# A change to a kernel

A Trainium2 kernel in raw Bass. Each change is traced through the code before it is run; then its result is given, and at the end why.

## The inputs

From the reference program:

~~~python
D_MODEL = 1024
BATCH = 1
SEQ = 512
DEPTH = 2
DEC_BATCH = 8
DEC_SEQ = 8
PAST_LEN = 4096
PAGE_SIZE = 128
ROPE_THETA = 500000.0
NORM_EPS = 1e-6
NEG_INF = -1e30
N_MLA_LAYERS = (DEPTH + 1) // 2
N_SWA_LAYERS = DEPTH // 2
MLA_HEADS = 16
MLA_Q_LORA = 384
MLA_KV_LORA = 256
MLA_NOPE = 64
MLA_ROPE = 32
MLA_V = 64
MLA_QBLK = 128
MLA_SCALE = (MLA_NOPE + MLA_ROPE) ** -0.5
SWA_HEADS = 16
SWA_KV_HEADS = 4
SWA_GROUP = SWA_HEADS // SWA_KV_HEADS
SWA_HEAD_DIM = D_MODEL // SWA_HEADS
SWA_ROT = SWA_HEAD_DIM // 4
SWA_SCALE = SWA_HEAD_DIM ** -0.5
WINDOW = 128
PEER_HEADS = 8
PEER_N_KEYS = 128
PEER_N_EXPERTS = PEER_N_KEYS * PEER_N_KEYS
PEER_TOPK = 16
PEER_KEY_DIM = 256
PEER_HALF = PEER_KEY_DIM // 2
PEER_BLOCK = 64
kernel_name = 'hybrid_mla_swa_peer_adaln_step'
~~~

The reference program's inputs, by name, type and shape:

~~~text
x_prompt: float32 [1, 512, 1024]
x_sample: float32 [8, 8, 1024]
cache_mla_ckv: float32 [1, 320, 128, 256]
cache_mla_kpe: float32 [1, 320, 128, 32]
cache_swa_k: float32 [1, 8, 128, 4, 64]
cache_swa_v: float32 [1, 8, 128, 4, 64]
page_table: int32 [8, 32]
c_prompt: float32 [1, 1024]
c_sample: float32 [8, 1024]
ln1_g: float32 [2, 1024]
ln2_g: float32 [2, 1024]
w_mod: float32 [2, 1024, 6144]
b_mod: float32 [2, 6144]
mla_w_in: float32 [1, 1024, 672]
mla_q_norm: float32 [1, 384]
mla_kv_norm: float32 [1, 256]
mla_w_uq: float32 [1, 384, 1536]
mla_w_uk: float32 [1, 256, 16, 64]
mla_w_uv: float32 [1, 256, 16, 64]
mla_w_o: float32 [1, 1024, 1024]
swa_w_qkv: float32 [1, 1024, 1536]
swa_b_qkv: float32 [1, 1536]
swa_sinks: float32 [1, 16]
swa_w_o: float32 [1, 1024, 1024]
peer_w_q: float32 [2, 1024, 2048]
peer_sub_keys: float32 [2, 8, 2, 128, 128]
peer_u: float32 [2, 16384, 1024]
peer_v: float32 [2, 16384, 1024]
final_g: float32 [1024]
~~~

## The kernel

This version passes the check below. Parts that the changes do not touch are left out, as marked.

~~~python
from contextlib import ExitStack, contextmanager
import numpy as np
import concourse.bass as bass
from concourse import mybir
ALU = mybir.AluOpType
ACT = mybir.ActivationFunctionType
F32 = mybir.dt.float32
I32 = mybir.dt.int32
U32 = mybir.dt.uint32
AX_X = mybir.AxisListType.X
P = 128
D = 1024
DC = D // P
SEQ = 512
NTP = SEQ // P
NT = NTP + 1
DB = 8
DS = 8
NS = DB * DS
# ... lines 20 to 24 left out
H = 16
QL, KL, NOPE, ROPE = 384, 256, 64, 32
QH = NOPE + ROPE
MLA_SCALE = float(QH) ** -0.5
HD = 64
KVH = 4
GRP = H // KVH
ROT = HD // 4
SWA_SCALE = float(HD) ** -0.5
SWA_N = (H + 2 * KVH) * HD
PH, NK, TOPK, HALF = 8, 128, 16, 128
HK = PH * TOPK
# ... lines 37 to 46 left out
class Chain:
    def __init__(self, eng, done):
        self.eng, self.done, self.base, self.n = eng, done, 0, 0
    def round(self, base):
        self.base, self.n = base, 0
    def step(self, ins):
        ins.then_inc(self.done, 1)
        self.n += 1
        self.eng.wait_ge(self.done, self.base + self.n)
# ... lines 56 to 58 left out
    def end(self, per):
        assert self.n == per, (self.n, per)
        self.eng.wait_ge(self.done, self.base + self.n)
def wait_apart(eng, sem, value, settled):
    if isinstance(value, int):
        eng.wait_ge(sem, value)
        return
    value = eng.to_reg(value)
    eng.wait_ge(*settled)
    eng.wait_ge(sem, value)
def build(nc, a, o):
    with ExitStack() as ctx:
        def sbuf(stack, name, shape, dt=F32, side="left"):
            return stack.enter_context(nc.sbuf_tensor(name, shape, dt, side=side))
        live = []
        def sem(name):
            live.append(nc.alloc_semaphore(name=name))
            return live[-1]
# ... lines 77 to 89 left out
        sb = lambda name, shape, dt=F32: sbuf(ctx, name, shape, dt)
        psum = ctx.enter_context(nc.psum_tensor("bank", [P, 8, 512], F32))
        bank = [psum[:, i, :] for i in range(8)]
        x = sb("x", [P, NT, D])
        ident = sb("ident", [P, P])
        mod = [sb("mod_prompt", [P, 3 * D]), None]
        stat = sb("stat", [P, 6])
        rstd = sb("rstd", [P, 4])
        junk = sb("junk", [P, D])
        def tiles(eng, body):
            with eng.Fori(0, NTP) as t:
                body(t, 0)
            body(NTP, 1)
        landed = [nc.alloc_semaphore(name=f"rows_in{i}") for i in range(RING)]
# ... lines 104 to 114 stand in the diff
        renew_semaphores()
        final_norm(nc, a, o, sbuf, sem, x, stat, rstd, junk, tiles)
@contextmanager
def sample_modulation(sbuf, mod, n):
    with ExitStack() as s:
        mod[1] = sbuf(s, f"mod_sample{n}", [P, 3 * D])
        yield
        mod[1] = None
def setup(nc, a, sbuf, sem, bank, x, ident, cT, stat):
    s = ExitStack()
    c9 = sbuf(s, "c9", [DB + 1, D])
    e9 = sbuf(s, "e9", [DB + 1, D])
    loaded, c_in = sem("su_loaded"), sem("su_c_in")
    e_done, silu_done, cT_ps, cT_done = sem("su_e"), sem("su_silu"), sem("su_cT_ps"), sem("su_cT")
    with nc.Block() as block:
# ... lines 130 to 139 left out
        def _(act):
# ... lines 141 to 143 left out
            nc.scalar.copy(cT[:], bank[0][:, 0:DC * (DB + 1)].rearrange("p (c n) -> p c n", c=DC)).then_inc(cT_done, 1)
        @block.vector
        def _(dve):
            ch = Chain(dve, silu_done)
            nc.vector.memset(stat[:, 3:4], EPS)
            nc.vector.memset(stat[:, 4:6], -0.5)
            dve.wait_ge(e_done, 1)
            ch.step(nc.vector.tensor_scalar(e9[:], e9[:], 1.0, None, ALU.add))
            ch.step(nc.vector.reciprocal(e9[:], e9[:]))
            ch.inc(nc.vector.tensor_tensor(c9[:], c9[:], e9[:], ALU.mult))
        @block.tensor
        def _(pe):
            pe.wait_ge(silu_done, 3)
            for c in range(DC):
                last = pe.transpose(bank[0][:, c * (DB + 1):(c + 1) * (DB + 1)], c9[:, c * P:(c + 1) * P],
                                    ident[0:DB + 1, 0:DB + 1])
            last.then_inc(cT_ps, 1)
# ... lines 161 to 168 stand in the diff
    gain = sbuf(s, "mr_gain", [P, ROUNDS, 512])
    rows = sbuf(s, "mr_rows", [P, ROUNDS, 512])
    w_in = [[sem(f"mr_w_in{k}{j}") for j in range(STRIPS)] for k in range(2)]
    vec_in, S_ps, S_row, S_gain, S_st = [sem("mr_" + n) for n in "vec_in row_ps row gained stored".split()]
    def chunk(q):
        ls, n = divmod(q, 6)
        return ls, n, ls // 2, ls % 2
    scaled = [q for q in range(STRIPS * ROUNDS) if q % 6 in (2, 3)]
    strip = lambda j: slice(32 * j, 32 * j + N)
    with nc.Block() as block:
        @block.sync
        def _(sp):
            def load(r):
                for j in range(STRIPS):
                    ls, n, layer, sub = chunk(r * STRIPS + j)
                    src = a["w_mod"][layer][:, sub * 3 * D + n * 512:sub * 3 * D + (n + 1) * 512]
                    sp.dma_start(w[r % 2][j][:], src.rearrange("(c p) n -> p c n", p=P)).then_inc(w_in[r % 2][j], 16)
            load(0)
            for q in range(STRIPS * ROUNDS):
                ls, n, layer, sub = chunk(q)
                r, j = divmod(q, STRIPS)
                src = a["b_mod"][layer:layer + 1, sub * 3 * D + n * 512:sub * 3 * D + (n + 1) * 512]
                sp.dma_start(bias[strip(j), r, :], src.to_broadcast([N, 512])).then_inc(vec_in, 16)
                if q in scaled:
# ... lines 193 to 201 stand in the diff
                for j in range(STRIPS):
                    pe.wait_ge(w_in[r % 2][j], 16 * (r // 2 + 1))
                if r >= 2:
                    pe.wait_ge(S_row, STRIPS * (r - 1))
                for c in range(DC):
                    for j in range(STRIPS):
                        last = pe.matmul(bank[STRIPS * (r % 2) + j][strip(j), :], cT[:, c, :], w[r % 2][j][:, c, :],
                                         start=(c == 0), stop=(c == DC - 1))
                last.then_inc(S_ps, 1)
        @block.vector
        def _(dve):
            dve.wait_ge(vec_in, 16 * (STRIPS * ROUNDS + len(scaled)))
            for r in range(ROUNDS):
                dve.wait_ge(S_ps, r + 1)
                for j in range(STRIPS):
                    nc.vector.tensor_tensor(rows[strip(j), r, :], bank[STRIPS * (r % 2) + j][strip(j), :], bias[strip(j), r, :],
                                            ALU.add).then_inc(S_row, 1)
                dve.wait_ge(S_row, STRIPS * (r + 1))
                for j in range(STRIPS):
                    if r * STRIPS + j in scaled:
                        nc.vector.scalar_tensor_tensor(out=rows[strip(j), r, :], in0=rows[strip(j), r, :], scalar=1.0,
                                                       in1=gain[strip(j), r, :], op0=ALU.add, op1=ALU.mult).then_inc(S_gain, 1)
        @block.scalar
        def _(act):
            for r in range(ROUNDS):
                act.wait_ge(S_row, STRIPS * (r + 1))
                if any(q < STRIPS * (r + 1) for q in scaled):
                    act.wait_ge(S_gain, sum(q < STRIPS * (r + 1) for q in scaled))
                for j in range(STRIPS):
                    ls, n, layer, sub = chunk(r * STRIPS + j)
                    act.dma_start(mod_rows[:, ls, n * 512:(n + 1) * 512], rows[strip(j), r, :]).then_inc(S_st, 16)
            act.wait_ge(S_st, 16 * STRIPS * ROUNDS)
    s.close()
def load_modulation(nc, sem, mod, mod_rows, ls, kinds=(0, 1)):
    S_in = sem(f"lm{ls}_in")
    with nc.Block() as block:
        @block.sync
        def _(sp):
            if 0 in kinds:
                sp.dma_start(mod[0][:], mod_rows[0:1, ls, :].to_broadcast([P, 3 * D])).then_inc(S_in, 16)
            if 1 in kinds:
                for half in range(2):
                    sp.dma_start(mod[1][half * NS:(half + 1) * NS, :],
                                 mod_rows[1:DB + 1, ls, :].unsqueeze(1).to_broadcast([DB, DS, 3 * D])).then_inc(S_in, 16)
            sp.wait_ge(S_in, 16 * ((0 in kinds) + 2 * (1 in kinds)))
def rms(nc, rstd, stat, cols, added, count):
    n = cols.stop - cols.start
    nc.gpsimd.tensor_tensor(rstd[:, cols], stat[:, cols], stat[:, 3:4].to_broadcast([P, n]), ALU.add).then_inc(added, 1)
    nc.gpsimd.wait_ge(added, count)
    return nc.gpsimd.tensor_tensor(rstd[:, cols], rstd[:, cols], stat[:, 4:4 + n], ALU.pow)
def squares_of_tiles(nc, x, junk, squares, done):
    for t in range(NT):
        if t:
            nc.scalar.wait_ge(done, t)
        nc.scalar.activation(junk[:], x[:, t, :], ACT.Square, scale=D ** -0.5, accum_out=squares[:, t:t + 1]).then_inc(done, 1)
def rms_of_tiles(nc, rms_inv, squares, stat, squared, added, done):
    nc.gpsimd.wait_ge(squared, NT)
    nc.gpsimd.tensor_tensor(rms_inv[:], squares[:], stat[:, 3:4].to_broadcast([P, NT]), ALU.add).then_inc(added, 1)
    nc.gpsimd.wait_ge(added, 1)
    nc.gpsimd.tensor_tensor(rms_inv[:], rms_inv[:], stat[:, 4:5].to_broadcast([P, NT]), ALU.pow).then_inc(done, 1)
def norm_steps(nc, ch, x, mod, rstd, h, t, kind):
# ... lines 263 to 269 stand in the diff
    qlT = sbuf(kept, "qlT", [P, 2, DB, P], side="right")
    qpT = sbuf(kept, "qpT", [P, DB, P], side="right")
    s = ExitStack()
    o_tok = sbuf(s, "o_tok", [P, NTP, D])
    with ExitStack() as s0:
        ckv = sbuf(s0, "ckv", [P, NT, KL])
        ckvT = sbuf(s0, "ckvT", [P, 2, NT * P])
        kpe = sbuf(s0, "kpe", [P, NT, ROPE])
        wuk = sbuf(s0, "wuk", [P, 2, H * NOPE])
        wuv = sbuf(s0, "wuv", [P, 2, H * HD])
        kT = sbuf(s0, "kT", [QH, NT * P])
        q = sbuf(s0, "q", [P, NT, H * QH])
# ... lines 282 to 288 stand in the diff
    return ckvS, ckvTS, kpeT, qlT, qpT
def mla_project(nc, a, o, sbuf, sem, bank, x, ident, mod, stat, rstd, junk, tiles, q, ckv, ckvT, kpe, kT, wuk, wuv):
    s = ExitStack()
    ZN = QL + KL + ROPE
    w_in = sbuf(s, "mp_w_in", [P, DC, ZN])
    w_uq = sbuf(s, "mp_w_uq", [P, QL // P, H * QH])
    qn = sbuf(s, "mp_qn", [P, QL])
    kvn = sbuf(s, "mp_kvn", [P, KL])
    cos = sbuf(s, "mp_cos", [P, NT, ROPE])
    sin = sbuf(s, "mp_sin", [P, NT, ROPE])
    h = sbuf(s, "mp_h", [P, D])
    squares = sbuf(s, "mp_squares", [P, NT])
    rms_inv = sbuf(s, "mp_rms_inv", [P, NT])
    hT = sbuf(s, "mp_hT", [P, DC, P])
# ... lines 303 to 308 left out
    names = "w_in vec_in x_ss h_ready hT_ps hT_ready z_ps z_ss latT_ps latT_ready q_ps q_copied dve_step stored later kept x_rms z_rms first added rms_step"
    (S_w, S_vec, S_xss, S_h, S_hTps, S_hT, S_zps, S_zss, S_latTps, S_latT, S_qps, S_qcp, S_dve,
     S_st, S_later, S_kept, S_xr, S_zr, S_1, S_add, S_x2) = [sem("mp_s_" + n) for n in names.split()]
    HB = ROPE // 2
    LAT_AT, PER = 2 + 4, 2 + 4 + 4
    with nc.Block() as block:
        @block.sync
        def _(sp):
            sp.dma_start(qn[:], a["mla_q_norm"][0:1, :].to_broadcast([P, QL])).then_inc(S_vec, 16)
            sp.dma_start(kvn[:], a["mla_kv_norm"][0:1, :].to_broadcast([P, KL])).then_inc(S_vec, 16)
# ... lines 319 to 322 left out
            sp.dma_start(wuk[:], a["mla_w_uk"][0].rearrange("(c p) h n -> p c (h n)", p=P)).then_inc(S_later, 16)
            sp.dma_start(wuv[:], a["mla_w_uv"][0].rearrange("(c p) h n -> p c (h n)", p=P)).then_inc(S_later, 16)
# ... lines 325 to 332 left out
        def _(pool):
            nc.gpsimd.memset(rstd[:], 0.0).then_inc(S_1, 1)
            rms_of_tiles(nc, rms_inv, squares, stat, S_xss, S_x2, S_xr)
            def body(t, kind):
                wait_apart(pool, S_zss, 2 * t + 2, (S_1, 1))
                rms(nc, rstd, stat, slice(1, 3), S_add, t + 1).then_inc(S_zr, 1)
# ... lines 339 to 341 left out
            tiles(pool, body)
        @block.scalar
        def _(act):
            squares_of_tiles(nc, x, junk, squares, S_xss)
            def body(t, kind):
# ... lines 347 to 351 left out
                nc.scalar.activation(junk[:, 0:QL], bank[2][:, 0:QL], ACT.Square, scale=QL ** -0.5,
                                     accum_out=stat[:, 1:2]).then_inc(S_zss, 1)
                nc.scalar.activation(junk[:, QL:QL + KL], bank[3][:, 0:KL], ACT.Square, scale=KL ** -0.5,
                                     accum_out=stat[:, 2:3]).then_inc(S_zss, 1)
                act.wait_ge(S_latTps, t + 1)
                nc.scalar.copy(cqT[:], bank[4][:, 0:QL].rearrange("p (c n) -> p c n", c=QL // P)).then_inc(S_latT, 1)
                nc.scalar.copy(ckvT[:, :, bass.ds(t * P, P)],
                               bank[5][:, 0:KL].rearrange("p (c n) -> p c n", c=2)).then_inc(S_latT, 1)
                nc.scalar.copy(kT[NOPE:QH, bass.ds(t * P, P)], bank[5][NOPE:QH, KL:KL + P]).then_inc(S_latT, 1)
# ... lines 361 to 363 left out
            tiles(act, body)
        @block.vector
        def _(dve):
# ... lines 367 to 370 left out
            def rotate(src, dst, c, sn, n):
                A, B = ta[:, 0:n, :], tb[:, 0:n, :]
                ch.inc(nc.vector.tensor_tensor(A, src, c.to_broadcast([P, n, ROPE]), ALU.mult))
                ch.inc(nc.vector.tensor_tensor(B[:, :, 0:HB], src[:, :, HB:ROPE], sn[:, :, 0:HB].to_broadcast([P, n, HB]), ALU.mult))
                ch.step(nc.vector.tensor_tensor(B[:, :, HB:ROPE], src[:, :, 0:HB], sn[:, :, HB:ROPE].to_broadcast([P, n, HB]), ALU.mult))
                ch.inc(nc.vector.tensor_tensor(dst, A, B, ALU.add))
            normed = Chain(dve, S_h)
            def norm(t, kind):
                normed.round(2 * t)
                norm_steps(nc, normed, x, mod, rms_inv[:, bass.ds(t, 1)], h, t, kind)
            def body(t, next_kind):
                ch.round(t * PER)
                dve.wait_ge(S_zr, t + 1)
                ch.inc(nc.vector.scalar_tensor_tensor(out=cq[:], in0=bank[2][:, 0:QL], scalar=rstd[:, 1:2], in1=qn[:],
                                                      op0=ALU.mult, op1=ALU.mult))
                dve.wait_ge(S_kept, t + START)
                ch.inc(nc.vector.scalar_tensor_tensor(out=ks[:], in0=bank[3][:, 0:KL], scalar=rstd[:, 2:3], in1=kvn[:],
                                                      op0=ALU.mult, op1=ALU.mult))
# ... lines 389 to 399 left out
            with dve.Fori(0, NTP - 1) as t:
# ... lines 401 to 404 left out
        def _(pe):
            pe.wait_ge(S_w, 32)
            def body(t, kind):
# ... lines 408 to 414 left out
                for c in range(DC):
                    pe.matmul(bank[2][:, 0:QL], hT[:, c, :], w_in[:, c, 0:QL], start=(c == 0), stop=(c == DC - 1))
                for c in range(DC):
                    last = pe.matmul(bank[3][:, 0:KL + ROPE], hT[:, c, :], w_in[:, c, QL:ZN],
                                     start=(c == 0), stop=(c == DC - 1))
# ... lines 420 to 432 left out
            tiles(pe, body)
    s.close()
def attend(nc, sbuf, sem, bank, s, tag, rounds, units, scale, prep, v_of, out_of, sink_of=None):
    U = len(units)
    KMAX = max(u["n"] for u in units)
    SB = 3
    sets = prep["sets"]
# ... lines 440 to 442 left out
    bias = sbuf(s, tag + "bias", [P, U])
# ... lines 444 to 449 left out
    names = "scores_ps bias_ready probs_ready probsT_ps probsT_ready out_ps out_free dve_step"
    S_sc, S_bias, S_pr, S_ptps, S_pt, S_ops, S_ofree, S_dve = [sem(tag + n) for n in names.split()]
    sink = sink_of is not None
    PER = sum(len(u["masks"]) + (4 if sink else 2) for u in units)
    def all_rounds(eng, name, body):
        if sets == 1:
            with eng.Fori(0, rounds) as i:
                prep[name](eng, i, 0)
                body(i, lambda u: None)
            return
        def run(i, last):
            def amid(u):
                if u == 1:
# ... lines 463 to 473 stand in the diff
                amid(u)
        all_rounds(pool, "pool", body)
    def pe_body(pe):
        def body(i, amid):
            def scores(u):
                un = units[u]
                if u % (U // sets) == 0:
                    prep["ready"](pe, sets * i + u // (U // sets))
                pe.matmul(score_bank(u)[:, 0:un["n"]], un["q"], un["k"], start=True, stop=True).then_inc(S_sc, 1)
            def values(u):
                keys = units[u]["keys"]
                wait_apart(pe, S_ofree, i * U + u + 1, prep["settled"])
                wait_apart(pe, S_pt, i * U + u + 1, prep["settled"])
# ... lines 487 to 492 left out
            for u, un in enumerate(units):
# ... lines 494 to 496 left out
                for j in range(un["n"] // P):
                    last = pe.transpose(turned_bank(u)[:, j * P:(j + 1) * P], probs[u % SB][:, j * P:(j + 1) * P], prep["ident"])
                last.then_inc(S_ptps, 1)
                if u:
                    values(u - 1)
                amid(u)
            values(U - 1)
        all_rounds(pe, "pe", body)
    def act_body(act):
        def body(i, amid):
            for u, un in enumerate(units):
                wait_apart(act, S_bias, i * U + u + 1, prep["settled"])
                if sink:
                    nc.scalar.activation(esink[:, u:u + 1], sink_of(i, u), ACT.Exp, bias=bias[:, u:u + 1])
                nc.scalar.activation(probs[u % SB][:, 0:un["n"]], score_bank(u)[:, 0:un["n"]], ACT.Exp,
                                     bias=bias[:, u:u + 1], scale=scale, accum_out=total[:, u:u + 1]).then_inc(S_pr, 1)
                amid(u)
        all_rounds(act, "act", body)
# ... lines 515 to 521 stand in the diff
                dve.wait_ge(S_sc, i * U + u + 1)
                for cols, mask in un["masks"]:
                    ch.step(nc.vector.tensor_tensor(b[:, cols], b[:, cols], mask, ALU.add))
                ch.step(nc.vector.tensor_reduce(top[:, u:u + 1], b[:, 0:un["n"]], AX_X, ALU.max))
                if sink:
                    ch.step(nc.vector.tensor_scalar(top[:, u:u + 1], top[:, u:u + 1], scale, sink_of(i, u), ALU.mult, ALU.max))
                nc.vector.tensor_scalar(bias[:, u:u + 1], top[:, u:u + 1], -1.0 if sink else -scale, None,
                                        ALU.mult).then_inc(S_bias, 1)
            def outputs(u):
                dve.wait_ge(S_ops, i * U + u + 1)
                if sink:
                    ch.step(nc.vector.tensor_tensor(total[:, u:u + 1], total[:, u:u + 1], esink[:, u:u + 1], ALU.add))
                ch.step(nc.vector.reciprocal(inv[:, u:u + 1], total[:, u:u + 1]))
                nc.vector.tensor_scalar(out_of(i, u), out_bank[:, 0:HD], inv[:, u:u + 1], None, ALU.mult).then_inc(S_ofree, 1)
            biases(0)
            biases(1)
            for u, un in enumerate(units):
                if u + 2 < U:
                    biases(u + 2)
                dve.wait_ge(S_ptps, i * U + u + 1)
# ... lines 542 to 551 stand in the diff
    wks = sbuf(s, "at_wks", [P, 2, NOPE])
    qT = [sbuf(s, f"at_qT{i}", [QH, SEQ]) for i in range(2)]
    kTs = [kT, sbuf(s, "at_kT1", [QH, SEQ])]
    causal = sbuf(s, "at_causal", [P, P])
    S_in, S_copied, S_qkps, S_qk, S_vps, S_v = [sem("at_" + n) for n in "mask_in copied qk_ps qk_ready v_ps v_ready".split()]
    S_kpe = sem("at_kpe_copied")
    def pool_prep(pool, h, odd):
        pool.wait_ge(S_qkps, h + START)
        nc.gpsimd.tensor_copy(qs[:], q[:, 0:NTP, bass.ds(h * QH, QH)])
        nc.gpsimd.tensor_copy(wks[:], wuk[:, :, bass.ds(h * NOPE, NOPE)]).then_inc(S_copied, 1)
    def pe_prep(pe, h, odd):
        pe.wait_ge(S_copied, h + 1)
        for t in range(NTP):
            pe.transpose(bank[0][0:QH, t * P:(t + 1) * P], qs[:, t, :], ident[:])
        for c in range(2):
            last = pe.matmul(bank[1][0:NOPE, :], wks[:, c, :], ckvT[:, c, 0:SEQ], start=(c == 0), stop=(c == 1))
        last.then_inc(S_qkps, 1)
    def act_prep(act, h, odd):
        act.wait_ge(S_qkps, h + 1 + START)
        nc.scalar.copy(qT[odd][:], bank[0][0:QH, :]).then_inc(S_qk, 1)
# ... lines 572 to 588 stand in the diff
            nc.gpsimd.tensor_copy(kTs[1][NOPE:QH, :], kT[NOPE:QH, 0:SEQ]).then_inc(S_kpe, 1)
            pool.wait_ge(S_kpe, 1)
            pool.sem_inc(S_qkps, START)
            pool_body(pool)
        @block.tensor
        def _(pe):
            for kt in range(NTP):
                for half in range(2):
                    for c in range(2):
                        last = pe.matmul(bank[2 * (kt % 4) + half][:], ckvT[:, c, kt * P:(kt + 1) * P],
                                         wuv[:, c, half * 512:(half + 1) * 512], start=(c == 0), stop=(c == 1))
                    last.then_inc(S_vps, 1)
            pe.wait_ge(S_v, 8)
            pe.wait_ge(S_kpe, 1)
# ... lines 603 to 610 left out
        def _(dve):
            dve.wait_ge(S_in, 16)
            dve_body(dve)
    s.close()
def mla_sample_queries(nc, sbuf, sem, bank, ident, q, kpe, ckv, ckvT, wuk, qlT, qpT, kpeT, ckvS, ckvTS):
    s = ExitStack()
# ... lines 617 to 620 left out
    S_cp, S_ps, S_w, S_ps2, S_rd, S_qlps = [sem("sq_" + n) for n in "copied w_ps w_ready q_ps q_ready ql_ps".split()]
    S_out = sem("sq_out")
    with nc.Block() as block:
        @block.gpsimd
        def _(pool):
# ... lines 626 to 629 left out
            nc.gpsimd.tensor_copy(ckvTS[:], ckvT[:, :, SEQ:SEQ + NS])
        @block.tensor
        def _(pe):
            for j in range(H // 2):
                for c in range(2):
                    n = 2 * j + c
                    last = pe.transpose(bank[n // 4][:, (n % 4) * P:(n % 4 + 1) * P], wuk[:, c, j * P:(j + 1) * P], ident[:])
            last.then_inc(S_ps, 1)
# ... lines 638 to 646 left out
            for h in range(H):
                r = slice((h % 2) * NOPE, (h % 2 + 1) * NOPE)
# ... lines 649 to 653 left out
        def _(act):
            act.wait_ge(S_ps, 1)
# ... lines 656 to 672 left out
def project_out(nc, w_o, tag, sbuf, sem, bank, x, ident, mod, junk, n_tiles, o_tok):
    s = ExitStack()
    w = sbuf(s, tag + "w", [P, DC, D])
    oT = sbuf(s, tag + "oT", [P, DC, n_tiles * P])
    S_tps, S_t, S_yps, S_scaled, S_added = [sem(tag + n) for n in "oT_ps oT_ready y_ps scaled added".split()]
# ... lines 678 to 680 left out
    with nc.Block() as block:
        @block.sync
        def _(sp):
            src = w_o.rearrange("(c p) n -> p c n", p=P)
            for n in range(2):
                sp.dma_start(w[:, :, n * 512:(n + 1) * 512], src[:, :, n * 512:(n + 1) * 512]).then_inc(w_in[n], 16)
# ... lines 687 to 715 left out
        def _(dve):
            for t in range(n_tiles):
                if t:
                    dve.wait_ge(S_added, t)
                for n in range(2):
                    dve.wait_ge(S_yps, 2 * t + n + 1)
                    nc.vector.tensor_tensor(junk[:, n * 512:(n + 1) * 512], product_bank(t, n)[:],
                                            mod[t // NTP][:, 2 * D + n * 512:2 * D + (n + 1) * 512], ALU.mult).then_inc(S_scaled, 1)
                dve.wait_ge(S_scaled, 2 * t + 2)
                nc.vector.tensor_tensor(x[:, t, :], x[:, t, :], junk[:], ALU.add).then_inc(S_added, 1)
    s.close()
def experts(nc, a, o, sbuf, sem, bank, x, ident, mod, mod_rows, stat, rstd, junk, landed, psum, latent, o_rows, latent_rows):
# ... lines 728 to 734 left out
    load_modulation(nc, sem, mod, mod_rows, 1, kinds=(0,))
    peer_keys(nc, a, sbuf, sem, bank, x, ident, mod, stat, rstd, junk, NTP, NTP, 0, h2, None, best, key, ranks)
    expert_rows(nc, a, o, sbuf, sem, bank, x, ident, mod, mod_rows, junk, stat, h2, best, key, ranks, landed, psum, latent, o_rows, latent_rows)
    s.close()
def rank_head(nc, ch, settled, halves, ranks, hd):
    def ranked(ins):
        ch.inc(ins)
        wait_apart(ch.eng, ch.done, ch.base + ch.n, settled)
# ... lines 743 to 753 left out
    wait_apart(ch.eng, ch.done, ch.base + ch.n, settled)
def peer_keys(nc, a, sbuf, sem, bank, x, ident, mod, stat, rstd, junk, n_tiles, n_first, layer, h2, hT, best, key, ranks):
# ... lines 756 to 771 left out
    S_xss, S_hTps, S_hT, S_n, S_qps, S_q, S_sps, S_s, S_dve, S_xr, S_add, S_twin = [sem(tag + n) for n in names.split()]
# ... lines 773 to 778 left out
    with nc.Block() as block:
# ... lines 780 to 790 left out
        def _(pool):
            pool.wait_ge(S_xss, n_tiles)
            nc.gpsimd.tensor_tensor(rms_inv[:], squares[:], stat[:, 3:4].to_broadcast([P, n_tiles]), ALU.add).then_inc(S_add, 1)
            pool.wait_ge(S_add, 1)
            nc.gpsimd.tensor_tensor(rms_inv[:], rms_inv[:], stat[:, 4:5].to_broadcast([P, n_tiles]), ALU.pow).then_inc(S_xr, 1)
# ... lines 796 to 882 left out
AT = [sum(SLOTS_OF[:n]) for n in range(len(TILES) + 1)]
# ... lines 884 to 918 left out
def expert_rows(nc, a, o, sbuf, sem, bank, x, ident, mod, mod_rows, junk, stat, h2, best, key, ranks, landed, psum, latent, o_rows, latent_rows):
# ... lines 920 to 942 left out
    (S_uf, S_vf, S_g, S_c, S_d, S_out, S_rank, S_in, S_sub, S_exp, S_gate, S_wide) = [sem("px_" + n) for n in names.split()]
# ... lines 944 to 950 left out
    ckv, ckvT, kpeT, qlT, qpT = latent
    KR = 4
    PC = NG + 1
# ... lines 954 to 962 left out
    bias = sbuf(s, "px_bias", [P, 2, PC])
# ... lines 964 to 969 left out
    (S_pages, S_mask, S_ktps, S_kt, S_sc, S_bias, S_pr, S_ptps, S_pt, S_pps, S_pd, S_kd) = [sem("px_" + n) for n in names.split()]
    names = "join_ready wgt_ready joined latent_stored"
    (S_join, S_wgt, S_fin, S_olst) = [sem("px_" + n) for n in names.split()]
    qk = room[:, 0:2560].rearrange("p (t n) -> p t n", t=2)
    v_rows = room[:, 2560:3584].rearrange("p (t n) -> p t n", t=NTP)
    kT = room[:, 3584:4608].rearrange("p (c n) -> p c n", c=2)
# ... lines 976 to 1001 left out
    (S_wu, S_m1, S_m2, S_c2, S_st, S_gp, S_kst, S_sel) = [sem("px_" + n) for n in names.split()]
    names = "squares root rms diag xT_ps hT_ready z_out roped qT_ps qT_ready a_scores a_bias a_probs a_pT_ps a_pT a_out sinkb esink normed oT_ps oT_ready x_ready h2_ready h2T_ps h2T_ready"
    (S_ss, S_root, S_rm, S_dg, S_xt, S_ht, S_ze, S_rope, S_qt, S_qe, S_as, S_ab, S_ap, S_at, S_ae, S_av, S_sb, S_es, S_on, S_ot, S_oe, S_xo, S_h2, S_h2t, S_h2e) = [
        sem("pd_" + n) for n in names.split()]
    names = "q_ready scores_ps scores_ready tops_done"
    (S_kqe, S_ks, S_kse, S_ktop) = [sem("pk_" + n) for n in names.split()]
# ... lines 1008 to 1026 left out
    (S_oli, S_sm, S_olps, S_olT, S_ops, S_otok, S_sot, S_soT, S_sm2, S_sm3, S_sm4, S_twin, S_z, S_sqt, S_sqe, S_skps, S_skt, S_ssc, S_sbi, S_spr, S_spt, S_spe, S_so, S_sor, S_oin, S_sc2, S_srope, S_new) = [
        sem("ps_" + n) for n in names.split()]
# ... lines 1029 to 1042 left out
        for at, stage, wide_n, layer in keys_users():
# ... lines 1044 to 1051 left out
    with nc.Block() as block:
        @block.sync
        def _(sp):
            sp.dma_start(iota[:], a["k_iota"]).then_inc(S_in, 16)
            sp.dma_start(pair[:], a["k_pair"]).then_inc(S_in, 16)
# ... lines 1057 to 1068 left out
            def load_item(n):
# ... lines 1070 to 1073 left out
                if kind != "wuv":
# ... lines 1075 to 1077 left out
                    src = table.rearrange("(c p) n -> p c n", p=P)[:, 2 * g:2 * g + 2, block_ * 512:(block_ + 1) * 512]
                    sp.dma_start(dst[:, 0:D].rearrange("p (c n) -> p c n", c=2), src).then_inc(done, 16)
                if kind == "qkv":
                    sp.dma_start(dst[:, D:D + P], bqkv[:, j * P:(j + 1) * P].to_broadcast([P, P])).then_inc(done, 16)
# ... lines 1082 to 1090 left out
            def sample_rows(dst, ls, at, done):
                for half in range(2):
                    sp.dma_start(dst[half * NS:(half + 1) * NS, :],
                                 mod_rows[1:DB + 1, ls, at:at + D].unsqueeze(1).to_broadcast([DB, DS, D])).then_inc(done, 16)
            sp.wait_ge(S_fin, DB)
            sp.dma_start(latent_rows, olat.rearrange("p b l -> p (b l)")).then_inc(S_olst, 16)
            with nc.allow_non_contiguous_dma(reason="two vectors of a thousand numbers"):
                sp.dma_start(shift1T[:], mod_rows[0, 2, 0:D].rearrange("(c p) -> p c", p=P)).then_inc(S_m1, 16)
                sp.dma_start(scale1T[:], mod_rows[0, 2, D:2 * D].rearrange("(c p) -> p c", p=P)).then_inc(S_m1, 16)
            sp.wait_ge(S_olst, 16)
            load_items(0, ("qkv",))
            for dst, src in ((band, a["k_band"]), (cos, a["k_cos16"]), (sin[:], a["k_sin16"]), (sinks[:], a["swa_sinks"][0:1, :].to_broadcast([P, H]))):
                sp.dma_start(dst, src).then_inc(S_c2, 16)
            for dst, ls, at in ((gate1, 2, 2 * D), (scale2, 3, D), (shift2, 3, 0)):
                sp.dma_start(dst, mod_rows[0:1, ls, at:at + D].to_broadcast([P, D])).then_inc(S_m2, 16)
            load_items(0, ("wo", "kw"))
            for name, src in (("swk_s", a["cache_swa_k"]), ("swv_s", a["cache_swa_v"])):
                sp.dma_start(o[name][0][:, 0:P - DS].rearrange("b t g d -> b (t g d)"),
                             src[0][:, DS:P].rearrange("b t g d -> b (t g d)")).then_inc(S_st, 16)
            load_items(1, ("qkv",))
            sp.wait_ge(S_out, 3 * 4)
            sp.dma_start(gate_p, mod_rows[0:1, 3, 2 * D:3 * D].to_broadcast([P, D])).then_inc(S_gp, 16)
# ... lines 1113 to 1135 left out
            sp.dma_start(snk, a["swa_sinks"].rearrange("a (h u) -> (a h) u", u=1).to_broadcast([H, DS]).rearrange("h (t u) -> h t u", u=1)).then_inc(S_sc2, 16)
            sp.wait_ge(S_srope, 1)
            sp.wait_ge(S_ze, 15)
            for b in range(DB):
                for name, rows in (("swk_s", s_qk[:, KC:KC + NKV]), ("swv_s", s_v)):
                    sp.dma_start(o[name][0, b, P - DS:P].rearrange("t g d -> t (g d)"), rows[b * DS:(b + 1) * DS, :]).then_inc(S_new, 16)
            sp.wait_ge(S_new, 16 * 2 * DB)
            sp.wait_ge(S_st, 32)
            def load_sequence(b):
                for dst, src in ((ka, o["swk_s"]), (va, o["swv_s"])):
                    sp.dma_start(dst[b % 2], src[0, b].rearrange("t g d -> t (g d)")).then_inc(skv_in[b % 2], 16)
                for dst, src in ((kb, a["cache_swa_k"]), (vb, a["cache_swa_v"])):
                    sp.dma_start(dst[b % 2][0:DS, :], src[0, b, 0:DS].rearrange("t g d -> t (g d)")).then_inc(skv_in[b % 2], 16)
# ... lines 1149 to 1163 left out
        def _(pool):
            def released(n):
                return (S_uf, u_slot[n] + 1) if n in u_slot else (S_vf, v_slot[n] + 1)
            def gather(table, slot, n):
# ... lines 1168 to 1171 left out
                at = x_of(t) * HK + slot - AT[t]
                pool.indirect_dma_start(row_buf[n % RING][:], None, table, offset(ap=experts[:, at:at + 1], axis=0)).then_inc(landed[n % RING], 16)
# ... lines 1174 to 1186 left out
        def _(dve):
            ch = Chain(dve, S_rank)
            kd = Chain(dve, S_kd)
            dve.wait_ge(S_in, 32)
# ... lines 1191 to 1222 left out
            def number(t):
                layer, xi = TILES[t]
                bt = bvt[:].rearrange("p (h k) -> p h k", h=PH)
                nc.vector.tensor_tensor(e[:, xi, :].rearrange("p (h k) -> p h k", h=PH), bt,
                                        bt[:, :, 0:1].to_broadcast([P, PH, TOPK]), ALU.subtract).then_inc(S_sub, 1)
                ch.step(nc.vector.scalar_tensor_tensor(out=num[:, 0, :], in0=num[:, 0, :], scalar=float(NK), in1=num[:, 1, :],
                                                       op0=ALU.mult, op1=ALU.add))
                at, base = xi * HK, float(layer * NK * NK)
# ... lines 1231 to 1236 left out
            def gate(t):
# ... lines 1238 to 1240 left out
                nc.vector.tensor_reduce(esum[:, :, 0], ev, AX_X, ALU.add).then_inc(S_gate, 1)
# ... lines 1242 to 1244 left out
                nc.vector.tensor_tensor(ev, ev, esum[:].to_broadcast([P, PH, TOPK]), ALU.mult).then_inc(S_gate, 1)
# ... lines 1246 to 1258 left out
            def add(t):
                layer, xi = TILES[t]
                rows = NS if xi == NTP else P
# ... lines 1262 to 1269 left out
                for n in range(2):
                    nc.vector.tensor_tensor(junk[0:rows, n * 512:(n + 1) * 512], bank[n][0:rows, :],
                                            g[0:rows, n * 512:(n + 1) * 512], ALU.mult).then_inc(S_out, 1)
                dve.wait_ge(S_out, 3 * t + 2)
                nc.vector.tensor_tensor(x[0:rows, xi, :], x[0:rows, xi, :], junk[0:rows, :], ALU.add).then_inc(S_out, 1)
            def latent_step(k):
                n, i = divmod(k, 4)
                b, g = divmod(n, PC)
                if i == 1 and n < PARTS:
                    cols = GP * P if g < NG else NS
                    src = bank[5][:, 0:cols]
# ... lines 1281 to 1286 left out
                    nc.vector.tensor_scalar(bias[:, b % 2, g:g + 1], ntop[:, b % 2, g:g + 1], MLA_SCALE, None, ALU.mult).then_inc(S_bias, 1)
                    if g == NG:
                        kd.step(nc.vector.tensor_reduce(one[:, b % 2, 1:2], ntop[:, b % 2, :], AX_X, ALU.min))
                        nc.vector.tensor_scalar(one[:, b % 2, 0:1], one[:, b % 2, 1:2], MLA_SCALE, None, ALU.mult).then_inc(S_join, 1)
# ... lines 1291 to 1298 left out
            def join(b):
# ... lines 1300 to 1309 left out
                nc.vector.tensor_tensor(olat[:, b:b + 1], part[:, 0:1], part[:, PC - 1:PC], ALU.add).then_inc(S_fin, 1)
            def rotate(rows, t, done):
# ... lines 1312 to 1319 left out
                nc.vector.tensor_tensor(v, ta, tb, ALU.add).then_inc(done, 1)
            def inverse(n, done):
# ... lines 1322 to 1327 left out
                nc.vector.tensor_tensor(rms, root, part_, ALU.mult).then_inc(S_rm, 1)
                dve.wait_ge(S_rm, done)
            def normed(t, col, done):
                kd.step(nc.vector.scalar_tensor_tensor(out=h2[:, t, :], in0=x[:, t, :], scalar=sq[:, 2 + col:3 + col], in1=scale2,
                                                       op0=ALU.mult, op1=ALU.mult))
                nc.vector.tensor_tensor(h2[:, t, :], h2[:, t, :], shift2, ALU.add).then_inc(S_h2, 1)
            def projected(t, half, src):
                cols = slice(half * 512, (half + 1) * 512)
                kd.step(nc.vector.tensor_tensor(h2[:, t, cols], src, gate1[:, cols], ALU.mult))
                nc.vector.tensor_tensor(x[:, t, cols], x[:, t, cols], h2[:, t, cols], ALU.add).then_inc(S_xo, 1)
            def pair_step(k, pr):
                if k == 1:
                    inverse(2, 2 * pr + 1)
                if k in (31, 32):
                    i = k - 31
                    if pr == 0 and i == 0:
                        dve.wait_ge(S_c2, 64)
                        nc.vector.tensor_scalar(nsinks[:], sinks[:], -1.0, None, ALU.mult).then_inc(S_sel, 1)
# ... lines 1346 to 1348 left out
                if off == 0 and 0 <= quad < 8:
# ... lines 1350 to 1355 left out
                    src = psum[:, 4:6, :].rearrange("p e (j n) -> p (e j) n", j=2)[:, :, 0:n]
# ... lines 1357 to 1363 left out
                    if q % 2:
                        dve.wait_ge(S_ab, 8 * pr + quad + 1)
                        nc.vector.tensor_tensor(a_sink[:, i, 8 * c:8 * c + 8], a_bias[:, i, 8 * c:8 * c + 8], sinks[:, 8 * c:8 * c + 8], ALU.add).then_inc(S_sb, 1)
                quad, off = divmod(k - 42, 3)
                if off == 0 and 0 <= quad < 8 and quad % 2:
# ... lines 1369 to 1375 left out
                    nc.vector.tensor_tensor(qk[:, i, c * 512:(c + 1) * 512].rearrange("p (h d) -> p h d", d=HD), bank[7].rearrange("p (h d) -> p h d", d=HD),
                                            a_total[:, i, cols].unsqueeze(2).to_broadcast([P, 8, HD]), ALU.mult).then_inc(S_on, 1)
# ... lines 1378 to 1421 left out
            def sample1_step(k):
# ... lines 1423 to 1432 left out
                if k == 35:
                    dve.wait_ge(S_z, 1)
                    dve.wait_ge(S_sqt, 1)
                    for c in range(2):
                        for half in range(2):
                            src = bank[4][half * HD:(half + 1) * HD, c * GRP * NS:(c + 1) * GRP * NS].rearrange("p (j b t) -> p b j t", j=GRP, b=DB)
                            nc.vector.tensor_copy(qbd[half * HD:(half + 1) * HD, :, c, 2 * c + half], src).then_inc(S_sqe, 1)
# ... lines 1440 to 1449 left out
                if off == 0 and 0 <= b < DB:
# ... lines 1451 to 1457 left out
                    for g in range(KVH):
                        rows = slice(g * GRP * DS, (g + 1) * GRP * DS)
# ... lines 1460 to 1491 left out
        def _(act):
# ... lines 1493 to 1548 left out
            def pair_step(k, pr):
# ... lines 1550 to 1559 left out
                if k in (4, 5):
# ... lines 1561 to 1564 left out
                    for c in range(DC):
                        last = nc.scalar.activation(hT[:, c, i * P:(i + 1) * P], bank[4 + 2 * i + c // 4][:, c % 4 * P:(c % 4 + 1) * P], ACT.Identity,
                                                    bias=shift1T[:, c:c + 1], scale=scale1T[:, c:c + 1])
                    last.then_inc(S_ht, 1)
                m, i = divmod(k - 14, 8)
                if 0 <= m < 3 and i < 2:
                    act.wait_ge(S_wu, multiplied(ITEM["qkv", 4 * m + 3, pr], i))
                    src = bank[4 + 2 * (m % 2) + i]
# ... lines 1573 to 1585 left out
                if off == 0 and 0 <= quad < 8:
# ... lines 1587 to 1592 left out
                    for half in range(2):
                        for j in range(2):
                            hd = 8 * c + GRP * half + j0 + j
                            last = nc.scalar.activation(a_probs[:, 2 * half + j, 0:n], bank[4 + half][:, j * 2 * P:j * 2 * P + n], ACT.Exp,
                                                        bias=a_bias[:, i, hd:hd + 1], scale=SWA_SCALE, accum_out=a_total[:, i, hd:hd + 1])
# ... lines 1598 to 1654 left out
            def sample0_step(k):
                if k == 1:
                    act.wait_ge(S_olps, 1)
                    for q in range(4):
                        src = bank[4 + q][:].rearrange("p (b c h t) -> p c h b t", b=2, c=2, h=H)
# ... lines 1660 to 1683 left out
            def sample1_step(k):
# ... lines 1685 to 1691 left out
                if off == 0 and 0 <= m < 3:
                    act.wait_ge(S_wu, multiplied(ITEM["qkv", 4 * m + 3, 3], 0))
                    src = bank[4 + m]
# ... lines 1695 to 1751 left out
        def _(pe):
# ... lines 1753 to 1822 left out
            def pair_step(k, pr):
# ... lines 1824 to 1855 left out
                if off == 0 and 0 <= quad < 8:
# ... lines 1857 to 1865 left out
                    for j in range(2):
                        for half in range(2):
                            rows = slice(half * HD, (half + 1) * HD)
# ... lines 1869 to 1916 left out
            def keys_step(now):
# ... lines 1918 to 1930 left out
                if found is not None:
# ... lines 1932 to 1938 left out
                    rows = {0: hT, 1: hT, 2: s_hT[0], 3: s_hT[1]}[stage]
# ... lines 1940 to 2052 left out
def final_norm(nc, a, o, sbuf, sem, x, stat, rstd, junk, tiles):
# ... lines 2054 to 2056 left out
    S_in, S_ss, S_r, S_dve, S_st, S_add = [sem("fn_" + n) for n in "gain_in x_ss x_rms dve_step stored added".split()]
# ... lines 2058 to 2132 left out
~~~

## The check

Each version is built for the chip and then run in the instruction-level simulator with its race detector on. The run must end, and the outputs must be finite and agree with the reference within bounds. A version can fail by a data race, a semaphore race, a deadlock, NaN or inf, wrong values, a read of memory that it has not written, or a refusal by the build. The simulator fills memory that was never written with NaN and refuses most reads of bytes that still belong to an earlier tile.

## Change 1, to the kernel above

~~~diff
--- before.py
+++ after.py
@@ -104,11 +104,11 @@
         o_rows = nc.dram_tensor("swa_rows", (DB, DS, H, HD), F32).ap()
         latent_rows = nc.dram_tensor("latent_rows", (P, DB * KL), F32).ap()
         mod_rows = nc.dram_tensor("mod_rows", (DB + 1, 4, 3 * D), F32).ap()
+        kept = ExitStack()
         with nc.sbuf_tensor("cT", [P, DC, DB + 1], F32) as cT:
             setup(nc, a, sbuf, sem, bank, x, ident, cT, stat)
             modulation_rows(nc, a, sbuf, sem, bank, cT, mod_rows)
-        kept = ExitStack()
-        latent = mla(nc, a, o, sbuf, sem, bank, x, ident, mod, mod_rows, stat, rstd, junk, tiles, kept)
+            latent = mla(nc, a, o, sbuf, sem, bank, x, ident, mod, mod_rows, stat, rstd, junk, tiles, kept, cT)
         renew_semaphores()
         experts(nc, a, o, sbuf, sem, bank, x, ident, mod, mod_rows, stat, rstd, junk, landed, psum, latent, o_rows, latent_rows)
         kept.close()
@@ -161,8 +161,8 @@
     s.close()
 def modulation_rows(nc, a, sbuf, sem, bank, cT, mod_rows):
     s = ExitStack()
-    STRIPS = 4
-    ROUNDS = 4 * 6 // STRIPS
+    STRIPS = 3
+    ROUNDS = 6 // STRIPS
     N = DB + 1
     w = [[sbuf(s, f"mr_w{k}{j}", [P, DC, 512]) for j in range(STRIPS)] for k in range(2)]
     bias = sbuf(s, "mr_bias", [P, ROUNDS, 512])
@@ -193,9 +193,6 @@
                     g = a["ln1_g" if sub == 0 else "ln2_g"][layer:layer + 1, (n - 2) * 512:(n - 1) * 512]
                     sp.dma_start(gain[strip(j), r, :], g.to_broadcast([N, 512])).then_inc(vec_in, 16)
             load(1)
-            for r in range(2, ROUNDS):
-                sp.wait_ge(S_ps, r - 1)
-                load(r)
         @block.tensor
         def _(pe):
             for r in range(ROUNDS):
@@ -263,7 +260,7 @@
     ch.step(nc.vector.scalar_tensor_tensor(out=h[:], in0=x[:, t, :], scalar=rstd[:, 0:1], in1=mod[kind][:, D:2 * D],
                                            op0=ALU.mult, op1=ALU.mult))
     ch.step(nc.vector.tensor_tensor(h[:], h[:], mod[kind][:, 0:D], ALU.add))
-def mla(nc, a, o, sbuf, sem, bank, x, ident, mod, mod_rows, stat, rstd, junk, tiles, kept):
+def mla(nc, a, o, sbuf, sem, bank, x, ident, mod, mod_rows, stat, rstd, junk, tiles, kept, cT):
     ckvS = sbuf(kept, "ckvS", [P, KL], side="right")
     ckvTS = sbuf(kept, "ckvTS", [P, 2, NS], side="right")
     kpeT = sbuf(kept, "kpeT", [ROPE, NS], side="right")
@@ -282,7 +279,7 @@
         with sample_modulation(sbuf, mod, 0):
             load_modulation(nc, sem, mod, mod_rows, 0)
             mla_project(nc, a, o, sbuf, sem, bank, x, ident, mod, stat, rstd, junk, tiles, q, ckv, ckvT, kpe, kT, wuk, wuv)
-        mla_prompt(nc, a, sbuf, sem, bank, ident, q, ckvT, kT, wuk, wuv, o_tok)
+        mla_prompt(nc, a, sbuf, sem, bank, ident, q, ckvT, kT, wuk, wuv, o_tok, cT, mod_rows)
         mla_sample_queries(nc, sbuf, sem, bank, ident, q, kpe, ckv, ckvT, wuk, qlT, qpT, kpeT, ckvS, ckvTS)
     project_out(nc, a["mla_w_o"][0], "mo_", sbuf, sem, bank, x, ident, mod, junk, NTP, o_tok)
     s.close()
@@ -463,11 +460,11 @@
                     prep[name](eng, 2 * i + 1, 1)
                 if u == U // 2 + 1 and not last:
                     prep[name](eng, 2 * i + 2, 0)
+                prep["beside"](name, i, u)
             body(i, amid)
         prep[name](eng, 0, 0)
-        with eng.Fori(0, rounds - 1) as i:
-            run(i, False)
-        run(rounds - 1, True)
+        for i in range(rounds):
+            run(i, i == rounds - 1)
     def pool_body(pool):
         def body(i, amid):
             for u in range(U):
@@ -515,7 +512,7 @@
     def dve_body(dve):
         ch = Chain(dve, S_dve)
         nc.vector.memset(inv[:], 0.0).then_inc(S_ofree, 1)
-        with dve.Fori(0, rounds) as i:
+        for i in range(rounds):
             ch.round(i * PER)
             def biases(u):
                 un, b = units[u], score_bank(u)
@@ -542,10 +539,11 @@
                 nc.vector.tensor_copy(probsT[u % 2][:, 0:un["n"]], turned_bank(u)[:, 0:un["n"]]).then_inc(S_pt, 1)
                 if u:
                     outputs(u - 1)
+                prep["beside"]("dve", i, u)
             outputs(U - 1)
             ch.end(PER)
     return pool_body, pe_body, act_body, dve_body
-def mla_prompt(nc, a, sbuf, sem, bank, ident, q, ckvT, kT, wuk, wuv, o_tok):
+def mla_prompt(nc, a, sbuf, sem, bank, ident, q, ckvT, kT, wuk, wuv, o_tok, cT, mod_rows):
     s = ExitStack()
     v = sbuf(s, "at_v", [P, NTP, H * HD])
     qs = sbuf(s, "at_qs", [P, NTP, QH])
@@ -572,17 +570,90 @@
         nc.scalar.copy(kTs[odd][0:NOPE, 0:SEQ], bank[1][0:NOPE, :]).then_inc(S_qk, 1)
     def ready(pe, h):
         wait_apart(pe, S_qk, 2 * h + 2, (S_in, 16))
+    STRIPS, COLS = 2, 512
+    per = 3 * D // COLS
+    ROUNDS = 3 * per // STRIPS
+    N = DB + 1
+    mw = [sbuf(s, f"md_w{j}", [P, DC, COLS]) for j in range(STRIPS)]
+    bias, gain, rows = [sbuf(s, "md_" + n, [P, 2, COLS]) for n in ("bias", "gain", "rows")]
+    strip = lambda j: slice(64 + 32 * j, 64 + 32 * j + N)
+    md_in = [sem(f"md_w_in{j}") for j in range(STRIPS)]
+    S_mps, S_mrow, S_mgain = [sem("md_" + n) for n in "row_ps row gained".split()]
+    S_mvec, S_mst = [[sem(f"md_{n}{k}") for k in range(2)] for n in ("vec_in", "stored")]
+    scaled = lambda r: r % 3 == 1
+    gained = lambda r: STRIPS * sum(1 for k in range(r) if scaled(k))
+    vectors = lambda r: 16 * sum(STRIPS * (2 if scaled(k) else 1) for k in range(r % 2, r + 1, 2))
+    PE_AT = {(r // 2 + 1, 3 + 4 * (r % 2)): r for r in range(ROUNDS)}
+    DVE_AT = {(r // 2 + 1 + r % 2, 5 - 4 * (r % 2)): r for r in range(ROUNDS)}
+    def modulation_products(r):
+        pe = nc.tensor
+        for j in range(STRIPS):
+            pe.wait_ge(md_in[j], 16 * (r + 1))
+        pe.wait_ge(S_mrow, STRIPS * r)
+        for c in range(DC):
+            for j in range(STRIPS):
+                last = pe.matmul(bank[1][strip(j), :], cT[:, c, :], mw[j][:, c, :], start=(c == 0), stop=(c == DC - 1))
+        last.then_inc(S_mps, 1)
+    def modulation_sums(r):
+        dve = nc.vector
+        dve.wait_ge(S_mps, r + 1)
+        dve.wait_ge(S_mvec[r % 2], vectors(r))
+        if r >= 2:
+            dve.wait_ge(S_mst[r % 2], 16 * STRIPS * (r // 2))
+        for j in range(STRIPS):
+            nc.vector.tensor_tensor(rows[strip(j), r % 2, :], bank[1][strip(j), :], bias[strip(j), r % 2, :], ALU.add).then_inc(S_mrow, 1)
+        if scaled(r):
+            dve.wait_ge(S_mrow, STRIPS * (r + 1))
+            for j in range(STRIPS):
+                nc.vector.scalar_tensor_tensor(out=rows[strip(j), r % 2, :], in0=rows[strip(j), r % 2, :], scalar=1.0,
+                                               in1=gain[strip(j), r % 2, :], op0=ALU.add, op1=ALU.mult).then_inc(S_mgain, 1)
+    def beside(name, i, u):
+        if name == "pe" and (i, u) in PE_AT:
+            modulation_products(PE_AT[i, u])
+        if name == "dve" and (i, u) in DVE_AT:
+            modulation_sums(DVE_AT[i, u])
     units = [dict(head=g, t=n, q=qT[g][:, n * P:(n + 1) * P], k=kTs[g][:, 0:(n + 1) * P], n=(n + 1) * P,
                   masks=[(slice(n * P, (n + 1) * P), causal[:])], keys=list(range(n + 1))) for g in range(2) for n in range(NTP)]
     pool_body, pe_body, act_body, dve_body = attend(
         nc, sbuf, sem, bank, s, "at_", H // 2, units, MLA_SCALE,
-        dict(pool=pool_prep, pe=pe_prep, act=act_prep, ready=ready, sets=2, ident=ident[:], settled=(S_in, 16)),
+        dict(pool=pool_prep, pe=pe_prep, act=act_prep, ready=ready, sets=2, ident=ident[:], settled=(S_in, 16), beside=beside),
         v_of=lambda i, u, kt: v[:, kt, bass.ds((2 * i + units[u]["head"]) * HD, HD)],
         out_of=lambda i, u: o_tok[:, units[u]["t"], bass.ds((2 * i + units[u]["head"]) * HD, HD)])
     with nc.Block() as block:
         @block.sync
         def _(sp):
             sp.dma_start(causal[:], a["k_causal"]).then_inc(S_in, 16)
+            def load(r):
+                for j in range(STRIPS):
+                    ls, n = divmod(STRIPS * r + j, per)
+                    ls, at = 1 + ls, (1 + ls) % 2 * 3 * D + n * COLS
+                    src = a["w_mod"][ls // 2][:, at:at + COLS]
+                    sp.dma_start(mw[j][:], src.rearrange("(c p) n -> p c n", p=P)).then_inc(md_in[j], 16)
+            def load_vectors(r):
+                for j in range(STRIPS):
+                    ls, n = divmod(STRIPS * r + j, per)
+                    ls, at = 1 + ls, (1 + ls) % 2 * 3 * D + n * COLS
+                    sp.dma_start(bias[strip(j), r % 2, :], a["b_mod"][ls // 2:ls // 2 + 1, at:at + COLS].to_broadcast([N, COLS])).then_inc(S_mvec[r % 2], 16)
+                    if scaled(r):
+                        g = a["ln1_g" if ls % 2 == 0 else "ln2_g"][ls // 2:ls // 2 + 1, n * COLS - D:(n + 1) * COLS - D]
+                        sp.dma_start(gain[strip(j), r % 2, :], g.to_broadcast([N, COLS])).then_inc(S_mvec[r % 2], 16)
+            load(0)
+            load_vectors(0)
+            load_vectors(1)
+            for r in range(ROUNDS):
+                if r + 1 < ROUNDS:
+                    sp.wait_ge(S_mps, r + 1)
+                    load(r + 1)
+                sp.wait_ge(S_mrow, STRIPS * (r + 1))
+                if scaled(r):
+                    sp.wait_ge(S_mgain, gained(r + 1))
+                for j in range(STRIPS):
+                    ls, n = divmod(STRIPS * r + j, per)
+                    sp.dma_start(mod_rows[:, 1 + ls, n * COLS:(n + 1) * COLS], rows[strip(j), r % 2, :]).then_inc(S_mst[r % 2], 16)
+                if r + 2 < ROUNDS:
+                    load_vectors(r + 2)
+            for k in range(2):
+                sp.wait_ge(S_mst[k], 16 * STRIPS * len(range(k, ROUNDS, 2)))
             sp.wait_ge(S_in, 16)
         @block.gpsimd
         def _(pool):
~~~

### Trace

1. Hunks in order.
 - build: `kept` is created earlier, and `mla` runs inside the `cT` scope and receives `cT`.
 - modulation_rows: `STRIPS` 4→3 and `ROUNDS` 6→2, with the refill loop for r≥2 removed. It touches banks 0..5, `w_in`, `vec_in`, `S_ps`, `S_row`, `S_gain` and `S_st`.
 - mla and mla_prompt: new argument `cT`, and for mla_prompt also `mod_rows`.
 - attend: the `Fori` loops become Python loops, and a `beside` hook is called in `amid` and in the DVE body.
 - mla_prompt: nine modulation rounds of two strips, with `mw`, `bias`, `gain`, `rows`, bank[1] partitions 64.. and 96.., nine new semaphores, and SP loads and stores.

2. modulation_rows by hand. There are 6 chunks, q=0..5, all with ls=0. `scaled` is [2, 3].
 - r=0: banks 0,1,2 at partitions 0,32,64. r=1: banks 3,4,5.
 - SP issues 6 bias and 2 gain DMAs, and DVE waits for 16*(6+2)=128, which agrees.
 - PE waits `w_in[r % 2][j]` ≥ 16*(r//2+1)=16, and each semaphore receives exactly one DMA.
 - The removed loop held `sp.wait_ge(S_ps, r - 1)`, which protected refills of `w`. No refill remains, so nothing lost its guard. `if r >= 2` never fires and all banks are distinct.
 - ACT waits `S_gain` ≥1 then ≥2. Chunk 2 is scaled in r=0 and chunk 3 in r=1, so the counts match. The final wait is 16*3*2=96 for six stores.
 - `mod_rows[:, 0, :]` is complete at that block's end, before `load_modulation(... 0)`.

3. Do the new rounds cover the other three sets? `per`=3072//512=6 and `ROUNDS`=18//2=9.
 - r=0: q=0,1, so ls'=1, layer 0, at=3D+0 and 3D+512.
 - r=1: n=2,3, scaled. The gain slice n*512-1024 gives 0 and 512 of `ln2_g`, since ls'=1 is odd.
 - r=4: q=8,9, ls'=2, n=2,3, layer 1, at=n*512, `ln1_g`. 4%3==1, so it is scaled.
 - r=8: q=16,17, ls'=3, n=4,5, layer 1, at=3D+n*512.
 - The store goes to `1 + ls` with the raw ls, giving sets 1..3. The old formula placed the same chunks the same way. The tuple assignment evaluates its right side with the old ls, so `(1 + ls) % 2` is correct.

4. Are all hooks reached? There are rounds i=0..7 and U=8.
 - PE_AT: r0 (1,3), r1 (1,7), r2 (2,3), ..., r8 (5,3).
 - DVE_AT: r0 (1,5), r1 (2,1), r2 (2,5), r3 (3,1), ..., r8 (5,5).
 - All keys are distinct and within range. `amid(u)` runs for every u on PE, and the DVE hook runs for every u.

5. Can the engines lock?
 - DVE (1,5) waits `S_mps`≥1 from PE (1,3), which precedes PE's unit-5 work that DVE has already seen through `S_ptps`.
 - PE (1,7) waits `S_mrow`≥2 from DVE (1,5). DVE needs from PE only the turns of unit 5, values(4) and scores up to unit 7 at most. Exactly where PE issues scores is left out (494 to 496), but it must be early enough for unit 7's own turn at u=7, which precedes PE's hook.
 - DVE (2,1) waits `S_mps`≥2 from PE (1,7), earlier in PE's order. PE (2,3) waits `S_mrow`≥4 from DVE (2,1), which needs PE only up to unit 1 turns, values(0) and scores(3), all before PE's hook at 3.
 - The pattern repeats to r8.
 - SP starts with load(0) and vectors 0 and 1. For r it waits `S_mps`≥r+1, then `S_mrow`. DVE sums r need vectors(r), issued after round r-2's rows, and stores of r-2, issued before those vectors. No cycle.

6. Buffer reuse.
 - `mw[j]`: load(r+1) follows `S_mps`≥r+1. The increment is on the last matmul, and the Trainium skill's TensorE page says MATMULs complete in program order, so strip 0's reads are done too.
 - bank[1] strips: PE waits `S_mrow`≥2r, after both sums of r-1.
 - `bias[r%2]`: load_vectors(r+2) follows `S_mrow`≥2(r+1).
 - `gain`: slot 1 is loaded for r=1 and r=7, slot 0 for r=4. The r=1 readers are covered by `S_mgain`≥gained(2)=2.
 - `rows[r%2]`: DVE waits `S_mst[r % 2]`≥32*(r//2). For r=2 that is 32, two stores; for r=8, 128, four rounds of two. The in-place scaling waits `S_mrow` first, so the same-engine read after write is fenced.

7. Can a wait be met by other increments? `md_in[j]` has one DMA in flight. `S_mvec[k]`: vectors(0)=32, vectors(1)=64, vectors(2)=64, vectors(4)=128, vectors(7)=64+32+32+64=192. Each is the entire issued total for its parity at that moment, because the next batch follows DVE's sums. `S_mst` is the same. The final waits are 160 and 128, for five and four rounds. Parity splitting therefore avoids premature satisfaction.

8. Does bank[1] collide? `pe_prep` writes, and ACT reads, `bank[1][0:NOPE]`, quadrants 0 and 1. The strips start at 64 and 96, quadrants 2 and 3. DVE's sums at u=5 and u=1 may coincide with the prep at those same units. The PSUM page measured different quadrants of one bank as clean, and `first_mm` clears only the quadrants written. The two interleaved strip groups are also in different quadrants, and different column tiles may share a bank. `score_bank`, `turned_bank` and `out_bank` are chosen in left-out lines; three, two and one banks fit beside 0 and 1. The earlier value products use all of bank 1, but PE waits `S_v` ≥ 8 before attention.

9. Operand rules. Matmul output is 9 partitions × 512 fp32, one bank. DVE takes one PSUM input plus `bias` on the same partitions; the scaling has two SBUF inputs in the same quadrant. `cT` was written by `setup` and stays allocated. DMA rows cover exactly the partitions DVE wrote.

10. Space in mla_prompt, bytes per partition.
 - x 20480, ident 512, mod_prompt 12288, stat+rstd 40, junk 4096, cT 288: 37704.
 - Right side: 1024+512+256+8192+4096=14080, giving 51784.
 - o_tok 16384: 68168.
 - ckv 5120, ckvT 5120, kpe 640, wuk 8192, wuv 8192, kT 2560, q 30720: 128712.
 - v 16384, qs 1536, wks 512, qT 4096, kT1 2048, causal 512: 153800.
 - mw 32768 and three of 4096: 198856.
 - attend: probs 3*2048 and probsT 2*2048 (widths inferred from use) make 209096, plus about five 32-byte columns: about 209256.
 The usable amount is about 208 KiB, leaving about 3.6 KB. `mod_sample0` is already released. It fits, with hidden declarations as the residual risk.

11. mla_project grows only by cT's 288 bytes. The printed buffers total about 193 KB there, and the hidden scratch (cq, cqT, ks, ta, tb) looks like about 9 KB. Stack order holds: `kept` is on the right side, and everything left-side in `mla` closes before `cT`.

12. Unrolling. `wait_apart` with an int takes the direct wait. What did the skipped settled wait protect? It was `S_in`, the causal mask, read only by DVE, which has its own `dve.wait_ge(S_in, 16)`. `bass.ds` receives ints, as the old last trip already did. `ch.end(PER)` is unaffected, since the sums do not use `ch`.

13. Consumers. `load_modulation(..., 1)` runs after the block whose SP waits both `S_mst` totals, so `mod_rows` sets 1..3 have landed. mla itself reads set 0 only.

14. Weighing. No fault was found. The riskiest new access is the strips sharing bank[1] with head preparation, closed by `slice(64 + 32 * j, 64 + 32 * j + N)` against `bank[1][0:NOPE]`. Next is the space margin of some 3.6 KB. The forecast is a pass.

Verdict before the run: it passes the check (chance of passing: 83 in 100).

### Result

The version passed the check.

## Why change 1 passed

A near version failed with a semaphore race:

~~~text
SemaphoreRace: DVE (I-2057) waits for semaphore $164 md_vec_in >= 32, which can be met by SP (I-652) (incremented it to 16), SP (I-653) (incremented it to 32) and also by SP (I-656) (incremented it to 80), SP (I-657) (incremented it to 96): on hardware the wait may pass after either.
~~~

From that version to this one:

~~~diff
--- before.py
+++ after.py
@@ -579,8 +579,9 @@
     strip = lambda j: slice(64 + 32 * j, 64 + 32 * j + N)
     md_in = [sem(f"md_w_in{j}") for j in range(STRIPS)]
-    S_mvec, S_mps, S_mrow, S_mgain, S_mst = [sem("md_" + n) for n in "vec_in row_ps row gained stored".split()]
+    S_mps, S_mrow, S_mgain = [sem("md_" + n) for n in "row_ps row gained".split()]
+    S_mvec, S_mst = [[sem(f"md_{n}{k}") for k in range(2)] for n in ("vec_in", "stored")]
     scaled = lambda r: r % 3 == 1
     gained = lambda r: STRIPS * sum(1 for k in range(r) if scaled(k))
-    vectors = lambda r: 16 * sum(STRIPS * (2 if scaled(k) else 1) for k in range(r + 1))
+    vectors = lambda r: 16 * sum(STRIPS * (2 if scaled(k) else 1) for k in range(r % 2, r + 1, 2))
     PE_AT = {(r // 2 + 1, 3 + 4 * (r % 2)): r for r in range(ROUNDS)}
     DVE_AT = {(r // 2 + 1 + r % 2, 5 - 4 * (r % 2)): r for r in range(ROUNDS)}
@@ -597,7 +598,7 @@
         dve = nc.vector
         dve.wait_ge(S_mps, r + 1)
-        dve.wait_ge(S_mvec, vectors(r))
+        dve.wait_ge(S_mvec[r % 2], vectors(r))
         if r >= 2:
-            dve.wait_ge(S_mst, 16 * STRIPS * (r - 1))
+            dve.wait_ge(S_mst[r % 2], 16 * STRIPS * (r // 2))
         for j in range(STRIPS):
             nc.vector.tensor_tensor(rows[strip(j), r % 2, :], bank[1][strip(j), :], bias[strip(j), r % 2, :], ALU.add).then_inc(S_mrow, 1)
@@ -633,8 +634,8 @@
                     ls, n = divmod(STRIPS * r + j, per)
                     ls, at = 1 + ls, (1 + ls) % 2 * 3 * D + n * COLS
-                    sp.dma_start(bias[strip(j), r % 2, :], a["b_mod"][ls // 2:ls // 2 + 1, at:at + COLS].to_broadcast([N, COLS])).then_inc(S_mvec, 16)
+                    sp.dma_start(bias[strip(j), r % 2, :], a["b_mod"][ls // 2:ls // 2 + 1, at:at + COLS].to_broadcast([N, COLS])).then_inc(S_mvec[r % 2], 16)
                     if scaled(r):
                         g = a["ln1_g" if ls % 2 == 0 else "ln2_g"][ls // 2:ls // 2 + 1, n * COLS - D:(n + 1) * COLS - D]
-                        sp.dma_start(gain[strip(j), r % 2, :], g.to_broadcast([N, COLS])).then_inc(S_mvec, 16)
+                        sp.dma_start(gain[strip(j), r % 2, :], g.to_broadcast([N, COLS])).then_inc(S_mvec[r % 2], 16)
             load(0)
             load_vectors(0)
@@ -649,8 +650,9 @@
                 for j in range(STRIPS):
                     ls, n = divmod(STRIPS * r + j, per)
-                    sp.dma_start(mod_rows[:, 1 + ls, n * COLS:(n + 1) * COLS], rows[strip(j), r % 2, :]).then_inc(S_mst, 16)
+                    sp.dma_start(mod_rows[:, 1 + ls, n * COLS:(n + 1) * COLS], rows[strip(j), r % 2, :]).then_inc(S_mst[r % 2], 16)
                 if r + 2 < ROUNDS:
                     load_vectors(r + 2)
-            sp.wait_ge(S_mst, 16 * STRIPS * ROUNDS)
+            for k in range(2):
+                sp.wait_ge(S_mst[k], 16 * STRIPS * len(range(k, ROUNDS, 2)))
             sp.wait_ge(S_in, 16)
         @block.gpsimd
~~~

The change could most easily have broken at the small vector loads. `load_vectors(0)` and `load_vectors(1)` are issued back to back, before anything waits on them.

In the near version both incremented one `S_mvec`. Round 0 brings two bias rows (16, 32). Round 1 is scaled and brings two bias and two gain rows (48, 64, 80, 96). The message says DVE's `>= 32` can be met by I-652 and I-653, or by I-656 and I-657, which took the count to 80 and 96. By that order those are the last two loads of round 1. The wait could thus pass while round 0's `bias` had not fully landed.

The message says only that the wait may pass after either set of loads. The rule is in the DMA page of the Trainium skill: DMAs finish independently, so when two in flight share one semaphore, a wait for the first one's count can pass before it has fully landed; the page's advice is one semaphore per in-flight slot.

Here `.then_inc(S_mvec[r % 2], 16)` splits the counts by slot. Within one parity, `load_vectors(r + 2)` follows `sp.wait_ge(S_mrow, STRIPS * (r + 1))`, and DVE produces that count only after its own vector wait. Each wait therefore asks for everything issued on its semaphore: 32, 64, 64, then 128 at r=4 and 192 at r=7.

The old `S_mst` wait, 32*(r-1) while stores of r-1 could be in flight, likely had the same fault; the message does not name it.

On a chip. No chip run of this version is shown, and a pass in the simulator leaves that open.

The trace in hindsight. The forecast was right. Step 7 decided it: "Each is the entire issued total for its parity at that moment", with recounted totals of 32, 64, 64, 128, 192 and final waits of 160 and 128. Step 14 nevertheless ranked the `bank[1]` strips as riskiest and left this place out.

Step 12 is false in part: "`bass.ds` receives ints, as the old last trip already did". That holds for Pool and PE through `run(rounds - 1, True)`. DVE ran every trip under `with dve.Fori(0, rounds) as i`, so its `out_of` had only the loop's value.

Steps 5, 8, 10 and 11 leaned on left-out lines: score order, bank choice, the attention buffers' widths, and hidden scratch. Step 10's printed sum recounts to 198856. The pass settles that the build fits and that the simulator saw no conflict.

To carry over. When DMAs for two buffer slots are issued before either is awaited, check that each wait's value equals everything issued so far on its own semaphore, apart from increments ordered after the wait or after the increments it counted. If it does not, look for one semaphore per slot and an order that holds back that slot's next batch.
